# A change to a kernel

A Trainium2 kernel in raw Bass. Each change is traced through the code before it is run; then its result is given, and at the end why.

## The inputs

From the reference program:

~~~python
D_MODEL = 1024
BATCH = 1
SEQ = 256
DEPTH = 1
HEAD_DIM = 64
N_HEADS_MOBA = 8
N_HEADS_SB = 8
D_MOBA = N_HEADS_MOBA * HEAD_DIM
D_SB = N_HEADS_SB * HEAD_DIM
MOBA_BLOCK = 256
MOBA_TOP_K = 3
Q_CHUNK = 128
ROPE_THETA = 500000.0
ROPE_DIM = HEAD_DIM // 4
D_FF = 2816
FFN_RES = 0.5
EPS = 1e-6
D_IN = 3 * D_MOBA + 3 * D_SB + 2 * D_MODEL
NEG = -1e30
N_HEADS_FOX = 8
N_HEADS_DSA = 8
N_IDX_HEADS = 8
IDX_DIM = 64
TOPK_MAX = 256
Q_BLOCK = 128
N_BUCKETS = 32
MAX_DISTANCE = 128
NEG_INF = -1e30
FOX_W = N_HEADS_FOX * HEAD_DIM
DSA_W = N_HEADS_DSA * HEAD_DIM
IDX_Q_W = N_IDX_HEADS * IDX_DIM
IN_SPLITS = (FOX_W, FOX_W, FOX_W, N_HEADS_FOX,
             DSA_W, HEAD_DIM, HEAD_DIM,
             IDX_Q_W, IDX_DIM, N_IDX_HEADS,
             D_MODEL, D_MODEL)
IN_WIDTH = 3 * FOX_W + N_HEADS_FOX + DSA_W + 2 * HEAD_DIM + IDX_Q_W + IDX_DIM + N_IDX_HEADS + 2 * D_MODEL
_drawn_inputs = setup_inputs
def setup_inputs(seed=0):
    out = dict(first_inputs(seed))
    for name, value in second_inputs(seed + 1).items():
        if name != "x":
            out[name + "_2"] = value
    return out
def setup_inputs(seed=0):
    import zlib
    import numpy as np
    out = dict(_drawn_inputs(seed))
    spreads = {}
    factors = {'b_gate': 8.0,
     'ffn1_norm_2': 4.404,
     'mix_norm_2': 3.404,
     'b_forget_2': 41.151,
     'fox_q_norm_2': 8.0,
     'fox_k_norm_2': 8.0,
     'dsa_q_norm_2': 8.0,
     'dsa_k_norm_2': 8.0,
     'ffn2_norm_2': 7.235,
     'rel_bias_2': 3.108}
    for name, (base, spread) in spreads.items():
        noise = np.random.default_rng([zlib.crc32(name.encode()), seed]).standard_normal(out[name].shape)
        drawn = base * np.exp(spread * noise) if base else spread * noise
        out[name] = __import__('jax').numpy.asarray(drawn.astype(out[name].dtype))
    for name, factor in factors.items():
        out[name] = (out[name] * factor).astype(out[name].dtype)
    return out
~~~

## The kernel

This version passes the check below. Parts that the changes do not touch are left out, as marked.

~~~python
from contextlib import ExitStack
import concourse.bass as bass
from concourse import mybir
F32 = mybir.dt.float32
F32R = mybir.dt.float32r
I32 = mybir.dt.int32
ALU = mybir.AluOpType
ACT = mybir.ActivationFunctionType
AX_X = mybir.AxisListType.X
P = 128
SEQ = 256
DM = 1024
FF = 2816
HD = 64
NH = 8
HW = NH * HD
KC = DM // P
TT = SEQ // P
NB = 512
CH = 256
NCH = FF // CH
# ... lines 22 to 24 left out
SC = 384
SLOTS = 4
RAWS = 6
UNIT = 2048
DMAS = 2
WARM = (5, 3, 1)
FFN_UNITS = 2 * NCH + NCH
PROJ = 10
MIX_UNITS = 2 * PROJ + 4 + 4
BASE = {}
_n = 0
for _ph, _k in (("F0", FFN_UNITS), ("M0", MIX_UNITS), ("F1", FFN_UNITS),
                ("F2", FFN_UNITS), ("M1", MIX_UNITS), ("F3", FFN_UNITS)):
# ... lines 38 to 45 stand in the diff
NW = 208
def steps_of(phase):
    b = BASE[phase]
    if phase[0] == "F":
        s = [[b + 2 * c, b + 2 * c + 1] for c in range(NCH)]
        d = b + 2 * NCH
        return s + [[u for u in (d + i, d + i + 1) if u < d + NCH] for i in range(0, NCH, 2)]
    return [[b + 2 * j, b + 2 * j + 1] for j in range(MIX_UNITS // 2)]
PHASES = ("F0", "M0", "F1", "F2", "M1", "F3")
STEPS = [(ph, i, us) for ph in PHASES for i, us in enumerate(steps_of(ph))]
def next_units(phase, i):
    n = next(k for k, s in enumerate(STEPS) if s[:2] == (phase, i)) + 1
# ... lines 58 to 62 left out
def items_of(b):
    if b == 0:
        out = [(10, "TR", ("qa", 0)), (11, "TR", ("ka", 0)), (12, "TR", ("qa", 1)), (14, "TR", ("ka", 1))]
        out += [(t, "SM", ("moba", h)) for h, t in enumerate((13, 15, 16, 17, 19, 20, 21, 22))]
        out += [(18, "TR", ("qb", 0)), (23, "TR", ("kb", 0)), (24, "TR", ("qb", 1)), (26, "TR", ("kb", 1))]
        out += [(t, "SB", ("sb", h)) for h, t in enumerate((25, 27, 28, 30, 31, 33, 34, 36))]
    else:
        out = [(6, "TR", ("iq", 0)), (7, "TR", ("iq", 1)), (9, "TR", ("ik", 0)), (12, "CU", ())]
        out += [(t, "IX", h) for h, t in enumerate((10, 10, 11, 11, 12, 13, 13, 14))]
        out += [(16, "TR", ("fq", 0)), (17, "TR", ("dk", 0)), (18, "TR", ("fq", 1))]
        out += [(19, "TR", ("fk", 0)), (20, "TR", ("fk", 1))]
        out += [(t, "SM", ("fox", h)) for h, t in enumerate((21, 22, 23, 24, 25, 26, 27, 28))]
        out += [(29, "TR", ("dq", 0)), (30, "TR", ("dq", 1))]
        out += [(t, "SM", ("dsa", h)) for h, t in enumerate((31, 32, 33, 34, 35, 36, 37, 38))]
# ... lines 77 to 120 left out
C_ID, C_CAUSAL, C_PAST, C_ONE, C_LE, C_GE, C_ALL = 0, 128, 512, 896, 1024, 1152, 1280
def build(nc, a, out):
    ctx = ExitStack()
    with ctx:
        def sb(name, shape, dt=F32):
            return ctx.enter_context(nc.sbuf_tensor(name, shape, dt))
        def sem(name):
            return ctx.enter_context(nc.semaphore(name))
        banks = ctx.enter_context(nc.psum_tensor("banks", [P, 8, NB], F32))
        bank = [banks[:, i, :] for i in range(8)]
# ... lines 131 to 137 left out
        xT = sb("xT", [P, KC, 2, SEQ], F32R)
        xT_hi, xT_lo = xT[:, :, 0, :], xT[:, :, 1, :]
# ... lines 140 to 144 left out
        with hid:
            hT_hi = hid.enter_context(nc.sbuf_tensor("hT_hi", [P, FF // P, SEQ], F32R))
            hT_lo = hid.enter_context(nc.sbuf_tensor("hT_lo", [P, FF // P, SEQ], F32R))
        mix = ctx.enter_context(ExitStack())
        def mb(name, shape, dt=F32):
            return mix.enter_context(nc.sbuf_tensor(name, shape, dt))
# ... lines 151 to 155 left out
        rest = [mb(f"rest{i}", [P, 4, SEQ], F32R) for i in range(2)]
# ... lines 157 to 175 left out
        index, work = gate[:, 1, DM:DM + SC], gate[:, 0, DM:DM + SC]
# ... lines 177 to 192 left out
        rstd = cols(14)
# ... lines 194 to 217 left out
        gsil = [gate[:, 0, DM + t * CH:DM + (t + 1) * CH] for t in range(TT)]
        rstd_diag = gate[:, 0, 0:SEQ]
        rstd_rows = gate[:, 1, DM:DM + SEQ]
        low_part = gate[:, 0, DM:DM + NB].rearrange("p (a s) -> p a s", a=2)
        pair_rows = [gate[:, i, DM + NB:2 * DM].rearrange("p (a s) -> p a s", a=2) for i in range(2)]
# ... lines 223 to 230 left out
        lo_done = sem("lo_done")
        unit_used = sem("unit_used")
        tile_done = sem("tile_done")
# ... lines 234 to 244 left out
        gained = sem("gained")
        x_turned = sem("x_turned")
        xT_hi_done = sem("xT_hi_done")
        xT_lo_done = sem("xT_lo_done")
        squared = sem("squared")
        rstd_done = sem("rstd_done")
        silu_done = sem("silu_done")
        h_done = sem("h_done")
        h_turned = sem("h_turned")
        hT_hi_done = sem("hT_hi_done")
        hT_lo_done = sem("hT_lo_done")
        diag_done = sem("diag_done")
        rows_mm = sem("rows_mm")
        rows_copied = sem("rows_copied")
        pair_done = sem("pair_done")
        low_copied = sem("low_copied")
        pair_summed = sem("pair_summed")
        pair_scaled = sem("pair_scaled")
# ... lines 263 to 265 left out
        pair_lo = sem("pair_lo")
# ... lines 267 to 324 left out
        warm = hT_lo[:, 20:22, :]
# ... lines 326 to 328 left out
        ones = const[:, C_ONE:C_ONE + P]
# ... lines 330 to 334 left out
                 ("ffn1_w_gate_2", "ffn1_w_up_2", "ffn1_w_down_2"),
                 ("ffn2_w_gate_2", "ffn2_w_up_2", "ffn2_w_down_2")]
        branch_w = [("w_branch_moba", "w_branch_sb"), ("w_branch_a_2", "w_branch_b_2")]
        out_w = ["w_out", "w_out_2"]
        proj_at = [[512 * j for j in range(PROJ)],
                   [2184, None, 0, 512, 1024, 1544, 2768, 3280, 3792, 4304]]
        gains = ["ffn1_norm", "mix_norm", "ffn2_norm", "final_norm",
                 "ffn1_norm_2", "mix_norm_2", "ffn2_norm_2"]
        GAIN_OF = {"F0": 0, "M0": 1, "F1": 2, "Z": 3, "F2": 4, "M1": 5, "F3": 6}
        Q_FFN = [(0, 0), (0, 1), (1, 0), (1, 1)]
# ... lines 345 to 363 stand in the diff
                eng.wait_ge(tile_done, TILES[ph] + PROJ + 4 + q // 2 + 1)
            else:
                eng.wait_ge(unit_used, BASE[ph] + MIX_UNITS - 2 + 2 * (q // 2))
        def wait_chunk(eng, ph, j, tt):
            if tt == 0:
                eng.wait_ge(tile_done, TILES[ph] + j + 1)
            else:
                eng.wait_ge(unit_used, BASE[ph] + 2 * j + 2)
        def gate_half(t):
            return t[:].rearrange("p (k n) -> p k n", k=4)[:, :, 0:CH]
        def up_half(t):
            return t[:].rearrange("p (k n) -> p k n", k=4)[:, :, CH:2 * CH]
# ... lines 376 to 384 left out
        def rsqrt(eng, link, who, dst, src, n, mean):
            v, y, t = (z[:, 0:n] for z in newton[who])
            y0 = guess[who][:, 0:n]
            link(eng.tensor_scalar(v, src, mean, EPS, ALU.mult, ALU.add))
            link(eng.tensor_scalar(y0, v.bitcast(I32), -0.5, float(0x5F3759DF), ALU.mult, ALU.add))
            link(eng.tensor_scalar(v, v, -0.5, None, ALU.mult))
# ... lines 391 to 423 left out
        def _(sp):
# ... lines 425 to 427 left out
            def free(u):
                if u >= RAWS:
                    sp.wait_ge(unit_used, u - RAWS + 1)
# ... lines 431 to 455 left out
            for ph in PHASES:
                u0 = BASE[ph]
# ... lines 458 to 484 left out
            for q, (tt, n) in enumerate(Q_FFN):
                sp.wait_ge(gained, 4 * 7 + q + 1)
                sp.dma_start(out[0, tt * P:(tt + 1) * P, n * NB:(n + 1) * NB],
                             x[:, tt, n * NB:(n + 1) * NB]).then_inc(stored, 16)
            sp.wait_ge(stored, 16 * 4)
        @block.gpsimd
        def _(pool):
# ... lines 492 to 499 left out
            pool.memset(freq[:, 0:1], INV_FREQ[0]).then_inc(gained, 4)
# ... lines 501 to 511 left out
            for m in range(1, 7):
                if m >= 2:
                    pool.wait_ge(gain_in, 16 * (m - 1))
                    pool.wait_ge(gained, 4 * (5 if m == 5 else m - 1))
                pool.dma_start(gain[m % 2][:], a[gains[m]].partition_broadcast(P)).then_inc(gain_in, 16)
                if m == 1:
# ... lines 518 to 522 left out
                    pool.wait_ge(unit_used, BASE["F0"] + FFN_UNITS)
# ... lines 524 to 530 left out
                if m == 5:
                    pool.wait_ge(unit_used, BASE["F2"] + FFN_UNITS)
# ... lines 533 to 553 left out
            for h in range(NH):
                ends = cum_bias(h).rearrange("p (k s) -> p k s", k=3)[:, 0:3:2, :]
                pool.tensor_tensor(ends, ends,
                                   causal[:, 0:P].rearrange("p (o s) -> p o s", o=1).to_broadcast([P, 2, P]),
                                   ALU.add).then_inc(cum_masked, 1)
# ... lines 559 to 568 left out
            for h in range(NH):
# ... lines 570 to 572 left out
                pool.tensor_tensor(soft[h % 2][:, P:SC], sel[:, P:SC], toep[:, h, :], ALU.add).then_inc(bias_ready, 1)
        @block.scalar
        def _(act):
# ... lines 576 to 580 left out
            def split_hi(u):
                n = 4 * NW if u in (NARROW, NARROW + 1) else UNIT
                act.wait_ge(raw_in[u % RAWS], landed(u))
                if u >= SLOTS:
                    act.wait_ge(unit_used, u - SLOTS + 1)
                act.activation(w_hi[u % SLOTS][:, 0:n], raw[u % RAWS][:, 0:n], ACT.Copy).then_inc(hi_done, 1)
            def turned_hi(ph, qs):
                for q in qs:
                    tt, n = quarters(ph)[q]
                    act.wait_ge(x_turned, 4 * PREP_OF[ph] + q + 1)
                    act.activation(xT_hi[:, 4 * n:4 * n + 4, tt * P:(tt + 1) * P],
                                   bank[turn_banks(ph)[q]][:].rearrange("p (k t) -> p k t", k=4),
                                   ACT.Copy).then_inc(xT_hi_done, 1)
            def first_x_hi(j):
                act.wait_ge(x_turned, j + 1)
                for i in range(2):
                    k = 2 * j + i
                    ins = act.activation(xT_hi[:, k, :], bank[4 + j][:, i * SEQ:(i + 1) * SEQ], ACT.Copy,
                                         scale=gain_cols[:, k:k + 1])
                ins.then_inc(xT_hi_done, 1)
            def square(g, after):
                for tt in range(TT):
                    act.wait_ge(gained, after[tt])
                    if 2 * g + tt > 0:
                        act.wait_ge(squared, 2 * g + tt)
                    act.activation(gate[:, 0, 0:DM], x[:, tt, :], ACT.Square,
                                   accum_out=ss[:, 2 * g + tt:2 * g + tt + 1]).then_inc(squared, 1)
# ... lines 608 to 654 stand in the diff
                u0 = BASE[ph]
                if ph == "F0":
                    act.wait_ge(gain_copied, 1)
                    for u in range(2):
                        if u == 0:
                            first_x_hi(0)
                            first_x_hi(1)
                        else:
                            act.wait_ge(first_half[1], 16)
                            act.activation(gate_half(w_hi[1]), gate_half(raw[1]), ACT.Copy).then_inc(first_half_hi[1], 1)
                            first_x_hi(2)
                            first_x_hi(3)
                        act.wait_ge(raw_in[u], landed(u))
                        act.activation(up_half(w_hi[u]), up_half(raw[u]), ACT.Copy).then_inc(hi_done, 1)
                else:
                    turned_hi(ph, range(4))
                split_hi(u0 + 2)
# ... lines 672 to 688 stand in the diff
                    pair_round(ph, c, 1)
                    if c < NCH - 1:
                        split_hi(u0 + 6 + 2 * c)
                for s in range(NCH + 1, NCH + 6):
                    for u in next_units(ph, s):
                        split_hi(u)
                    if ph == "F0" and s == NCH + 1:
                        act.wait_ge(vrow_mm, 1)
                        act.activation(lag_rows, bank[1][0:NH, 0:SC], ACT.Copy).then_inc(vrow_sb, 1)
                    if ph == "F0" and s == NCH + 2:
# ... lines 699 to 701 left out
            def mixer(b):
                ph = ("M0", "M1")[b]
                g = GAIN_OF[ph]
                turned_hi(ph, range(4))
                split_hi(BASE[ph] + 2)
                squares(ph)
                act.preload_act_table_set("natural_log_exp_and_others")
                def r(tt):
                    return rstd[:, 2 * g + tt:2 * g + tt + 1]
                def evac(j, tts=(0, 1)):
                    def mv(dst, src, last=False):
                        ins = act.activation(dst, src, ACT.Copy, scale=r(tt))
                        if last:
                            ins.then_inc(evac_act, 1)
                    if j == 0:
                        act.wait_ge(rstd_done, g + 1)
# ... lines 718 to 739 left out
                def gate_rows(j):
# ... lines 741 to 743 left out
                    for tt in range(TT):
                        wait_chunk(act, ph, j, tt)
                        act.activation(gate[:, tt, (j - 6) * NB:(j - 5) * NB], bank[2 * (j % 2) + tt][:], ACT.Copy,
                                       scale=r(tt)).then_inc(gated, 1)
                def sum_rows(it):
                    act.wait_ge(scored, it.i + 1)
                    act.activation(ncum[:, 0:P], bank[4 + it.i % 2][0:NH, 0:P], ACT.Copy, scale=-1.0)
                    act.activation(ncum[:, P:SC], bank[4 + it.i % 2][0:NH, 0:SEQ], ACT.Copy, scale=-1.0).then_inc(read_a, 1)
                def turn(it):
# ... lines 753 to 755 left out
                    if name == "dk":
                        act.activation(dk_twice[:], S[:, 0:SEQ], ACT.Copy, scale=hg[:, 3:4]).then_inc(qk_hi, 1)
                        return
                    if name == "ik":
                        act.activation(ik_twice, S[:, 0:SEQ], ACT.Copy).then_inc(qk_hi, 1)
                        return
                    scale = scale_of(name)
# ... lines 763 to 781 left out
                def scale_probs(it):
# ... lines 783 to 785 left out
                    act.activation(e[:, P:SC], e[:, P:SC], ACT.Copy, scale=rowinv[:, k + 1:k + 2]).then_inc(scaled_a, 1)
                def finish_head(it):
# ... lines 788 to 790 left out
                    act.activation(y_cols[br][r, h // 2, :], head_bank(it)[r, 0:SEQ], ACT.Copy).then_inc(head_read, 1)
# ... lines 792 to 796 left out
                def guess_heads(k):
# ... lines 798 to 800 left out
                    act.activation(head_guess[:, c], head_guess[:, c], ACT.Exp, scale=-0.5).then_inc(heads_guessed, 1)
                def copy_turned(it):
# ... lines 803 to 805 left out
                    act.activation(probT[it.m % 2][:], head_bank(it)[:, 0:SC], ACT.Copy).then_inc(copied, 1)
# ... lines 807 to 815 left out
                def relu(it):
# ... lines 817 to 819 left out
                    act.activation(soft[it.ix % 2][:], bank[4 + it.i % 2][:, 0:SC], ACT.Relu,
                                   scale=HD ** -0.5).then_inc(read_a, 1)
                def y_round(br, n):
                    heads = [it for it in HEADS if it.b == b and branch_of(it) == br]
                    act.wait_ge(head_read, heads[4 * n + 3].m + 1)
                    if br == 1:
                        act.wait_ge(unit_used, BASE[ph] + 2 * PROJ)
# ... lines 827 to 829 left out
                    act.activation(yT_hi[br][:, k, :], y_cols[br][:, k, :], ACT.Copy).then_inc(y_hi, 1)
                for slot in range(LAST_SLOT):
# ... lines 832 to 876 left out
                    if b == 0 and slot == 13:
                        act.wait_ge(tri_in, 16)
                        act.activation(tri_r[:, P:2 * P], ones, ACT.Copy)
                        act.activation(tri_r[:, 0:P], tri_ge, ACT.Copy).then_inc(tri_done, 1)
# ... lines 881 to 892 left out
                for q, (tt, n) in enumerate(Q_MIX):
                    act.wait_ge(m_turned, 4 * b + q + 1)
                    act.activation(xT_hi[:, 4 * n:4 * n + 4, tt * P:(tt + 1) * P],
                                   bank[4 + q][:].rearrange("p (k t) -> p k t", k=4), ACT.Copy).then_inc(mT_hi, 1)
# ... lines 897 to 909 left out
        def _(dve):
# ... lines 911 to 915 left out
            def split_lo(u):
                n = 4 * NW if u in (NARROW, NARROW + 1) else UNIT
                dve.wait_ge(hi_done, u + 1)
                r = u % RAWS
                dve.tensor_tensor(w_lo[r][:, 0:n], raw[r][:, 0:n], w_hi[u % SLOTS][:, 0:n], ALU.subtract).then_inc(lo_done, 1)
            def residual(ph, q):
# ... lines 922 to 931 left out
                dve.tensor_tensor(xg[:, tt, c], x[:, tt, c], w, ALU.mult).then_inc(gained, 1)
            def turned_lo(ph, q):
                tt, n = quarters(ph)[q]
                dve.wait_ge(xT_hi_done, 4 * PREP_OF[ph] + q + 1)
                t = slice(tt * P, (tt + 1) * P)
                dve.tensor_tensor(xT_lo[:, 4 * n:4 * n + 4, t],
                                  bank[turn_banks(ph)[q]][:].rearrange("p (k t) -> p k t", k=4),
                                  xT_hi[:, 4 * n:4 * n + 4, t], ALU.subtract).then_inc(xT_lo_done, 1)
            def first_x_lo(j):
                dve.wait_ge(xT_hi_done, j + 1)
# ... lines 942 to 945 left out
                ins.then_inc(xT_lo_done, 1)
            def seam(ph):
# ... lines 948 to 952 left out
                if ph == "F0":
# ... lines 954 to 956 left out
                    dve.tensor_copy(gain_cols, bank[2][:, 0:KC]).then_inc(gain_copied, 1)
                    dve.wait_ge(gain_copied, 1)
                    for u in range(2):
# ... lines 960 to 968 left out
                        dve.tensor_tensor(up_half(w_lo[u]), up_half(raw[u]), up_half(w_hi[u]), ALU.subtract)\
                            .then_inc(lo_done, 1)
                    return
                order = ("r0", "r1", "r2", "l0", "l1", "r3", "l2", "l3") if quarters(ph) == Q_MIX else \
# ... lines 973 to 975 left out
            def rms(g):
                dve.wait_ge(squared, 2 * (g + 1))
                rsqrt(dve, link, 0, rstd[:, 2 * g:2 * g + 2], ss[:, 2 * g:2 * g + 2], 2, 1.0 / DM).then_inc(rstd_done, 1)
                dve.wait_ge(rstd_done, g + 1)
            def two_norms():
                r3, r4 = rstd[:, 6:8], rstd[:, 8:10]
                for tt in range(TT):
                    dve.wait_ge(squared, 6 + tt + 1)
                    dve.tensor_tensor(x[:, tt, :], x[:, tt, :], gain[1][:], ALU.mult).then_inc(gained, 2)
                dve.wait_ge(squared, 8)
                link(dve.tensor_scalar(mean_sq, ss[:, 6:8], 1.0 / DM, EPS, ALU.mult, ALU.add))
                link(dve.reciprocal(mean_sq, mean_sq))
                split_lo(BASE["F2"] + 3)
                dve.wait_ge(squared, 10)
                link(dve.tensor_tensor(ss[:, 8:10], ss[:, 8:10], mean_sq, ALU.mult))
                rsqrt(dve, link, 0, rstd[:, 6:10], ss[:, 6:10], 4, 1.0 / DM).then_inc(rstd_done, 1)
                dve.wait_ge(rstd_done, 4)
                dve.tensor_tensor(r4, r4, r3, ALU.mult).then_inc(rstd_done, 1)
                dve.wait_ge(rstd_done, 5)
            def scale_x():
# ... lines 996 to 1008 stand in the diff
                if ph == "F0":
                    dve.wait_ge(ident_in, 16)
                for tt in range(TT):
                    dve.tensor_scalar(rstd_diag[:, tt * P:(tt + 1) * P], ident, rstd[:, 2 * g + tt:2 * g + tt + 1],
# ... lines 1013 to 1034 stand in the diff
            def ffn(ph):
                u0 = BASE[ph]
                seam(ph)
                split_lo(u0 + 2)
                if ph == "F2":
                    two_norms()
# ... lines 1041 to 1058 stand in the diff
                for s in range(NCH + 1, NCH + 6):
                    for u in next_units(ph, s):
                        split_lo(u)
                    if ph == "F0" and s == NCH + 1:
                        angles()
                    if ph == "F2" and s == NCH + 1:
                        scale_x()
            def angles():
                dve.wait_ge(pos_in, 32)
                dve.wait_ge(freq_set, 1)
# ... lines 1069 to 1074 left out
                for part in (-6.28125, -0.0019350051879882812, -3.0199159819567953e-07):
                    link(dve.scalar_tensor_tensor(sinr, cosr, part, sinr, ALU.mult, ALU.add))
                link(dve.tensor_scalar(sinr, sinr, 3.1415925, -3.1415925, ALU.min, ALU.max))
                link(dve.scalar_tensor_tensor(cosr, sinr, -1.0, sinr, ALU.mult, ALU.max))
                dve.tensor_scalar(cosr, cosr, -1.0, 1.5707963267948966, ALU.mult, ALU.add).then_inc(ang_done, 1)
            def mixer(b):
                ph = ("M0", "M1")[b]
                g = GAIN_OF[ph]
                u0 = BASE[ph]
                seam(ph)
                split_lo(u0 + 2)
                rms(g)
                dve.wait_ge(const_in, 32)
                def rotate():
# ... lines 1089 to 1092 left out
                    for tt in range(TT):
# ... lines 1094 to 1102 left out
                        dve.tensor_tensor(x2, t[2], t[3], ALU.add).then_inc(rows_ready, 1)
                def mean_heads(k):
                    c = norm_part(k)
                    rows = head_sums[:, c][:, 0:16].rearrange("p (t h) -> p t h", t=TT)
# ... lines 1107 to 1148 left out
                def gate_rows(j):
                    for tt in range(TT):
# ... lines 1151 to 1153 left out
                        dve.scalar_tensor_tensor(gate[:, tt, (j - 6) * NB:(j - 5) * NB], bank[2 * (j % 2) + tt][:],
                                                 rstd[:, 2 * g + tt:2 * g + tt + 1], b_row[j % 2][:],
                                                 ALU.mult, ALU.add).then_inc(evac_dve, 1)
# ... lines 1157 to 1184 left out
                def sb_clamp(it):
# ... lines 1186 to 1191 left out
                    dve.tensor_tensor(s[:], bank[4 + it.i % 2][:, 0:SC], past, ALU.add).then_inc(read_d, 1)
# ... lines 1193 to 1228 left out
                def select(tt):
# ... lines 1230 to 1240 left out
                    dve.tensor_tensor(sel[:, c], sel[:, c], causal[:, c], ALU.add).then_inc(selected, 1)
                def turn_rest(it):
# ... lines 1243 to 1257 left out
                    scale = scale_of(name)
# ... lines 1259 to 1271 left out
                def merge(br, qs=range(4)):
                    for q in qs:
                        tt, n = Q_MIX[q]
                        if tt == 0:
                            dve.wait_ge(tile_done, TILES[ph] + PROJ + 2 * br + n + 1)
                        else:
                            dve.wait_ge(unit_used, BASE[ph] + 20 + 2 * br + n + 1)
# ... lines 1279 to 1352 left out
                def merged_lo(q):
# ... lines 1354 to 1356 left out
                    dve.tensor_tensor(xT_lo[:, 4 * n:4 * n + 4, t],
                                      bank[4 + q][:].rearrange("p (k t) -> p k t", k=4),
                                      xT_hi[:, 4 * n:4 * n + 4, t], ALU.subtract).then_inc(mT_lo, 1)
# ... lines 1360 to 1376 left out
            for q, (tt, n) in enumerate(Q_FFN):
                c = slice(n * NB, (n + 1) * NB)
                wait_quarter(dve, "F3", q)
                dve.scalar_tensor_tensor(x[:, tt, c], acc_bank("F3", tt, n)[:], half_rstd[:, tt:tt + 1], x[:, tt, c],
                                         ALU.mult, ALU.add).then_inc(gained, 1)
        @block.tensor
        def _(pe):
# ... lines 1384 to 1387 left out
            def rows(u, width, k4, col=0, n=NB):
                o = k4 * width + col
                return w_hi[u % SLOTS][:, o:o + n], w_lo[u % RAWS][:, o:o + n]
            def four(u, tt, dst, k0, first, last, n=NB, hi=xT_hi, lo=xT_lo):
                for k4 in range(4):
                    mh, ml = rows(u, n, k4, 0, n)
                    m = three(dst, lambda z, k=k0 + k4: z[:, k, tt * P:(tt + 1) * P], hi, lo, mh, ml,
                              first and k4 == 0, last and k4 == 3)
                return m
            def turn_x(ph, q):
                tt, n = quarters(ph)[q]
                pe.wait_ge(gained, 4 * (3 if ph == "F2" else GAIN_OF[ph]) + q + 1)
                for k in range(4):
                    ins = pe.transpose(bank[turn_banks(ph)[q]][:, k * P:(k + 1) * P],
                                       xg[:, tt, n * NB + k * P:n * NB + (k + 1) * P], ident)
                ins.then_inc(x_turned, 1)
# ... lines 1404 to 1407 left out
            def warm_up():
# ... lines 1409 to 1413 left out
                pe.transpose(bank[2][:, 0:KC], gain_rows, ident[0:KC, 0:KC]).then_inc(row_spread, 1)
# ... lines 1415 to 1425 left out
            def first_columns(hf, s):
                c = slice(s * CH, (s + 1) * CH)
                for term in range(3):
                    if term == 0 and s == 0:
                        pe.wait_ge(first_half_hi[hf], 1)
                    elif term == 0:
                        pe.wait_ge(hi_done, hf + 1)
                    elif term == 1 and s == 0:
                        pe.wait_ge(first_half_lo, hf + 1)
                    elif term == 1:
                        pe.wait_ge(lo_done, hf + 1)
                    for j in (2 * hf, 2 * hf + 1):
                        if term == 0:
                            pe.wait_ge(xT_hi_done, j + 1)
                        if term == 2:
                            pe.wait_ge(xT_lo_done, j + 1)
                        for tt in range(TT):
                            for k in (2 * j, 2 * j + 1):
                                mh, ml = rows(hf, NB, k - 4 * hf, s * CH, CH)
                                m = pe.matmul(bank[tt][:, c], (xT_lo if term == 2 else xT_hi)[:, k, tt * P:(tt + 1) * P],
                                              ml if term == 1 else mh, start=k == 0 and s == 0 and term == 0,
                                              stop=k == KC - 1 and s == 1 and term == 2)
                            if hf == 1 and s == 1 and term == 2 and j == 3 and tt == 0:
                                m.then_inc(tile_done, 1)
                if s == 1:
                    m.then_inc(unit_used, 1)
            def begin(ph, batch):
                if ph == "F0":
                    warm_up()
                    first_turn(0)
                    for _ in range(WARM[2]):
                        zeros()
                    first_columns(0, 0)
                    first_turn(1)
                    first_columns(0, 1)
# ... lines 1461 to 1538 stand in the diff
                            mh, ml = rows(u, DM, k, n * NB)
                            m = three(acc_bank(ph, tt, n)[:], lambda z: z[:, 2 * d + k, tt * P:(tt + 1) * P],
                                      hT_hi, hT_lo, mh, ml, d == 0 and k == 0, d == NCH - 1 and k == 1)
                        if d == NCH - 1 and q < 3:
                            m.then_inc(tile_done, 1)
# ... lines 1544 to 1550 stand in the diff
                ph = ("M0", "M1")[b]
                u0 = BASE[ph]
                if b == 0:
                    pe.wait_ge(const_in, 32)
                    pe.wait_ge(vrow_sb, 1)
                def score_bank(it):
                    if it.i >= 2:
                        was = FLAT[it.i - 2]
                        pe.wait_ge(read_sem(was), was.read)
                    return bank[4 + it.i % 2]
                def read_sem(was):
                    return read_d if was.reader == "d" else read_a
                def sum_rows(it):
# ... lines 1564 to 1566 left out
                    pe.matmul(S[0:NH, P:SEQ], lgf[:, 0:8], ones, start=True, stop=False)
                    pe.matmul(S[0:NH, P:SEQ], lgf[:, 8:16], tri_le, start=False, stop=True).then_inc(scored, 1)
                def turn(it):
# ... lines 1570 to 1575 left out
                    elif name == "iq":
                        pe.wait_ge(evac_act, 14)
                    elif name == "ik":
                        pe.wait_ge(evac_act, 16)
                    elif name == "dq":
# ... lines 1581 to 1584 left out
                    if name in ("dk", "ik"):
                        rows = dk_rows[:] if name == "dk" else xg[:, :, 640:768]
# ... lines 1587 to 1659 left out
                def project(j, hf, tt):
                    u = u0 + 2 * j + hf
                    pe.wait_ge(lo_done, u + 1)
                    n = NB if proj_at[b][j] is not None else NW
                    if j == 0:
                        pe.wait_ge(xT_lo_done, 4 * PREP_OF[ph] + quarters(ph).index((tt, hf)) + 1)
# ... lines 1666 to 1673 left out
                    if tt == 1:
                        m.then_inc(unit_used, 1)
                    elif hf == 1:
                        m.then_inc(tile_done, 1)
                def branch(br, q):
                    n, tt = divmod(q, 2)
                    u = u0 + 20 + 2 * br + n
                    pe.wait_ge(lo_done, u + 1)
# ... lines 1682 to 1685 left out
                    for k4 in range(4):
                        if q == 0 and k4 % 2 == 0:
                            pe.wait_ge(y_lo, 4 * b + 2 * br + k4 // 2 + 1)
                        mh, ml = rows(u, NB, k4)
                        m = three(bank[2 * n + tt][:], lambda z: z[:, k4, tt * P:(tt + 1) * P], yT_hi[br], yT_lo[br],
                                  mh, ml, k4 == 0, k4 == 3)
                    m.then_inc(unit_used if tt else tile_done, 1)
# ... lines 1693 to 1720 left out
                def output(n, hf, tt):
                    u = u0 + 24 + 2 * n + hf
                    pe.wait_ge(lo_done, u + 1)
                    pe.wait_ge(mT_lo, 4 * b + Q_MIX.index((tt, hf)) + 1)
                    m = four(u, tt, bank[2 * n + tt][:], 4 * hf, hf == 0, hf == 1)
                    if tt == 1:
                        m.then_inc(unit_used, 1)
                    elif hf == 1:
                        m.then_inc(tile_done, 1)
# ... lines 1730 to 1787 left out
~~~

## The check

Each version is built for the chip and then run in the instruction-level simulator with its race detector on. The run must end, and the outputs must be finite and agree with the reference within bounds. A version can fail by a data race, a semaphore race, a deadlock, NaN or inf, wrong values, a read of memory that it has not written, or a refusal by the build. The simulator fills memory that was never written with NaN and refuses most reads of bytes that still belong to an earlier tile.

## Change 1, to the kernel above

~~~diff
--- before.py
+++ after.py
@@ -38,8 +38,9 @@
     BASE[_ph] = _n
     _n += _k
 UNITS = _n
-TILES = {"F0": 0, "M0": 4, "F1": 20, "F2": 24, "M1": 28, "F3": 44}
-PAIRS = 2 * (NCH - 1)
+TILES = {"F0": 0, "M0": 4, "F1": 20, "F2": 23, "M1": 26, "F3": 42}
+FIRST = {"F0": 1, "F1": 0, "F2": 0, "F3": 0}
+PAIRS = {"F0": 0, "F1": 2 * NCH - 2, "F2": 4 * NCH - 2, "F3": 6 * NCH - 2}
 FFN_OF = {"F0": 0, "F1": 1, "F2": 2, "F3": 3}
 PREP_OF = {"F0": 0, "M0": 1, "F1": 2, "F2": 3, "M1": 4, "F3": 5}
 NARROW = BASE["M1"] + 2
@@ -345,19 +346,22 @@
         Q_MIX = [(0, 0), (1, 0), (0, 1), (1, 1)]
         PREV = dict(zip(PHASES[1:], PHASES))
         NEXT = dict(zip(PHASES, PHASES[1:]))
-        EARLY = {"M0": 1, "F1": 2, "F2": 1, "M1": 1, "F3": 2}
         def quarters(ph):
-            return Q_MIX if ph in ("F0", "F1", "F3") else Q_FFN
+            return Q_MIX if ph[0] == "F" else Q_FFN
+        def down_quarters(ph):
+            return quarters(NEXT[ph]) if ph in NEXT else Q_FFN
         def turn_banks(ph):
-            return [4, 5, 6, 7] if ph in ("F0", "F1", "F3") else [0, 1, 6, 7]
+            return {"M": [0, 1, 2, 3], "F": [0, 1, 4, 6] if ph == "F2" else [4, 5, 6, 7]}[ph[0]]
         def acc_bank(ph, tt, n):
-            return bank[2 + 2 * tt + n] if ph[0] == "F" else bank[2 * n + tt]
+            return bank[4 + 2 * tt + n] if ph[0] == "F" else bank[2 * n + tt]
         def pair_banks(c, p):
-            return (2 if c % 2 else 0) + (2 * p if c % 2 else 6 * p)
+            return 4 * (c % 2) + 2 * p
+        def pairs_before(ph, c):
+            return PAIRS[ph] + 2 * (c - FIRST[ph])
         def wait_quarter(eng, ph, q):
             if ph[0] == "F":
                 if q < 3:
-                    eng.wait_ge(tile_done, TILES[ph] + 1 + q + 1)
+                    eng.wait_ge(tile_done, TILES[ph] + FIRST[ph] + q + 1)
                 else:
                     eng.wait_ge(unit_used, BASE[ph] + FFN_UNITS)
             elif q % 2 == 0:
@@ -608,47 +612,45 @@
             def squares(ph):
                 g = GAIN_OF[ph]
                 if ph == "F2":
-                    square(3, (14, 16))
+                    square(3, (15, 16))
                     split_hi(BASE[ph] + 3)
                     square(4, (18, 20))
                 elif quarters(ph) == Q_MIX:
                     square(g, (4 * g + 3, 4 * g + 4))
                 else:
                     square(g, (4 * g + 2, 4 * g + 4))
-            def silu(ph):
+            def first_silu():
                 for tt in range(TT):
                     if tt == 0:
-                        act.wait_ge(tile_done, TILES[ph] + 1)
+                        act.wait_ge(tile_done, 1)
                     else:
-                        act.wait_ge(unit_used, BASE[ph] + 2)
-                    g = GAIN_OF[ph]
-                    act.activation(gsil[tt], bank[tt][:, 0:CH], ACT.Silu,
-                                   scale=rstd[:, 2 * g + tt:2 * g + tt + 1]).then_inc(silu_done, 1)
-            def hidden_hi(ph):
-                act.wait_ge(h_turned, FFN_OF[ph] + 1)
-                act.activation(hT_hi[:, 0:2, :], bank[6].rearrange("p (k t) -> p k t", k=2), ACT.Copy).then_inc(hT_hi_done, 1)
+                        act.wait_ge(unit_used, 2)
+                    act.activation(gsil[tt], bank[tt][:, 0:CH], ACT.Silu, scale=rstd[:, tt:tt + 1]).then_inc(silu_done, 1)
+            def first_hidden_hi():
+                act.wait_ge(h_turned, 1)
+                act.activation(hT_hi[:, 0:2, :], bank[2].rearrange("p (k t) -> p k t", k=2), ACT.Copy).then_inc(hT_hi_done, 1)
             def rstd_rows_in(ph):
                 act.wait_ge(rows_mm, FFN_OF[ph] + 1)
-                act.activation(rstd_rows, bank[7][:, 0:SEQ], ACT.Copy).then_inc(rows_copied, 1)
+                act.activation(rstd_rows, bank[3][:, 0:SEQ], ACT.Copy).then_inc(rows_copied, 1)
             def low(ph, c, p):
-                n = PAIRS * FFN_OF[ph] + 2 * (c - 1) + p
+                n = pairs_before(ph, c) + p
                 if p == 0:
-                    act.wait_ge(pair_done, (NCH - 1) * FFN_OF[ph] + c)
+                    act.wait_ge(pair_done, n // 2 + 1)
                 else:
                     act.wait_ge(unit_used, BASE[ph] + 2 * c + 2)
-                if n % PAIRS:
+                if n:
                     act.wait_ge(pair_summed, n)
                 else:
-                    act.wait_ge(h_done, 2 * FFN_OF[ph] + 2)
+                    act.wait_ge(h_done, 2)
                 b = pair_banks(c, p)
                 act.activation(low_part, banks[:, b:b + 2, SEQ:NB], ACT.Copy).then_inc(low_copied, 1)
             def pair_gate(ph, c, p):
-                n = PAIRS * FFN_OF[ph] + 2 * (c - 1) + p
+                n = pairs_before(ph, c) + p
                 act.wait_ge(pair_scaled, n + 1)
                 r = pair_rows[p][:, 0, :]
                 act.activation(r, r, ACT.Silu).then_inc(pair_silu, 1)
             def pair_round(ph, c, p):
-                n = PAIRS * FFN_OF[ph] + 2 * (c - 1) + p
+                n = pairs_before(ph, c) + p
                 act.wait_ge(pair_h, n + 1)
                 act.activation(hT_hi[:, 2 * c + p, :], pair_rows[p][:, 0, :], ACT.Copy).then_inc(pair_hi, 1)
             def ffn(ph):
@@ -672,17 +674,24 @@
                 squares(ph)
                 if ph != "F2":
                     split_hi(u0 + 3)
-                act.wait_ge(rstd_done, GAIN_OF[ph] + 1)
-                silu(ph)
-                split_hi(u0 + 4)
-                hidden_hi(ph)
-                split_hi(u0 + 5)
-                rstd_rows_in(ph)
-                split_hi(u0 + 6)
-                for c in range(1, NCH):
+                if ph == "F0":
+                    act.wait_ge(rstd_done, 1)
+                    first_silu()
+                    split_hi(u0 + 4)
+                    first_hidden_hi()
+                    split_hi(u0 + 5)
+                    rstd_rows_in(ph)
+                    split_hi(u0 + 6)
+                else:
+                    split_hi(u0 + 4)
+                for c in range(FIRST[ph], NCH):
                     low(ph, c, 0)
-                    pair_gate(ph, c, 0)
+                    if c > 0:
+                        pair_gate(ph, c, 0)
                     low(ph, c, 1)
+                    if c == 0:
+                        rstd_rows_in(ph)
+                        pair_gate(ph, c, 0)
                     pair_round(ph, c, 0)
                     pair_gate(ph, c, 1)
                     split_hi(u0 + 5 + 2 * c)
@@ -996,13 +1005,13 @@
                 for tt in range(TT):
                     ins = dve.tensor_scalar(x[:, tt, :], x[:, tt, :], rstd[:, 6 + tt:7 + tt], None, ALU.mult)
                 link(ins)
-            def hidden(ph):
+            def first_hidden():
                 for tt in range(TT):
-                    dve.wait_ge(silu_done, 2 * FFN_OF[ph] + tt + 1)
+                    dve.wait_ge(silu_done, tt + 1)
                     dve.tensor_tensor(hs[tt], bank[tt][:, CH:2 * CH], gsil[tt], ALU.mult).then_inc(h_done, 1)
-            def hidden_lo(ph):
-                dve.wait_ge(hT_hi_done, FFN_OF[ph] + 1)
-                dve.tensor_tensor(hT_lo[:, 0:2, :], bank[6].rearrange("p (k t) -> p k t", k=2),
+            def first_hidden_lo():
+                dve.wait_ge(hT_hi_done, 1)
+                dve.tensor_tensor(hT_lo[:, 0:2, :], bank[2].rearrange("p (k t) -> p k t", k=2),
                                   hT_hi[:, 0:2, :], ALU.subtract).then_inc(hT_lo_done, 1)
             def spread_rstd(ph):
                 g = GAIN_OF[ph]
@@ -1013,22 +1022,24 @@
                                       None, ALU.mult).then_inc(diag_done, 1)
                 link(dve.tensor_scalar(half_rstd, rstd[:, 2 * g:2 * g + 2], 0.5, None, ALU.mult))
             def pair_sum(ph, c, p):
-                n = PAIRS * FFN_OF[ph] + 2 * (c - 1) + p
+                n = pairs_before(ph, c) + p
                 dve.wait_ge(low_copied, n + 1)
-                if n % PAIRS == 0:
+                b = pair_banks(c, p)
+                dve.tensor_tensor(pair_rows[p], banks[:, b:b + 2, 0:SEQ], low_part, ALU.add).then_inc(pair_summed, 1)
+            def pair_scale(ph, c, p):
+                n = pairs_before(ph, c) + p
+                if c == FIRST[ph]:
                     dve.wait_ge(rows_copied, FFN_OF[ph] + 1)
-                b = pair_banks(c, p)
-                r = pair_rows[p]
-                dve.tensor_tensor(r, banks[:, b:b + 2, 0:SEQ], low_part, ALU.add).then_inc(pair_summed, 1)
                 dve.wait_ge(pair_summed, n + 1)
-                dve.tensor_tensor(r[:, 0, :], r[:, 0, :], rstd_rows, ALU.mult).then_inc(pair_scaled, 1)
+                r = pair_rows[p][:, 0, :]
+                dve.tensor_tensor(r, r, rstd_rows, ALU.mult).then_inc(pair_scaled, 1)
             def pair_hidden(ph, c, p):
-                n = PAIRS * FFN_OF[ph] + 2 * (c - 1) + p
+                n = pairs_before(ph, c) + p
                 dve.wait_ge(pair_silu, n + 1)
                 r = pair_rows[p]
                 dve.tensor_tensor(r[:, 0, :], r[:, 0, :], r[:, 1, :], ALU.mult).then_inc(pair_h, 1)
             def pair_rest(ph, c, p):
-                n = PAIRS * FFN_OF[ph] + 2 * (c - 1) + p
+                n = pairs_before(ph, c) + p
                 dve.wait_ge(pair_hi, n + 1)
                 k = 2 * c + p
                 dve.tensor_tensor(hT_lo[:, k, :], pair_rows[p][:, 0, :], hT_hi[:, k, :], ALU.subtract).then_inc(pair_lo, 1)
@@ -1041,18 +1052,27 @@
                 else:
                     rms(GAIN_OF[ph])
                 spread_rstd(ph)
-                if ph != "F2":
+                if ph == "F0":
                     split_lo(u0 + 3)
-                hidden(ph)
-                split_lo(u0 + 4)
-                hidden_lo(ph)
-                split_lo(u0 + 5)
-                for c in range(1, NCH):
-                    pair_sum(ph, c, 0)
+                    first_hidden()
+                    split_lo(u0 + 4)
+                    first_hidden_lo()
+                    split_lo(u0 + 5)
+                else:
+                    pair_sum(ph, 0, 0)
+                    pair_sum(ph, 0, 1)
+                    if ph != "F2":
+                        split_lo(u0 + 3)
+                for c in range(FIRST[ph], NCH):
+                    if c:
+                        pair_sum(ph, c, 0)
+                    pair_scale(ph, c, 0)
                     pair_hidden(ph, c, 0)
                     split_lo(u0 + 4 + 2 * c)
                     pair_rest(ph, c, 0)
-                    pair_sum(ph, c, 1)
+                    if c:
+                        pair_sum(ph, c, 1)
+                    pair_scale(ph, c, 1)
                     pair_hidden(ph, c, 1)
                     split_lo(u0 + 5 + 2 * c)
                     pair_rest(ph, c, 1)
@@ -1461,78 +1481,109 @@
                     first_columns(1, 0)
                     first_columns(1, 1)
                     return
-                turn_x(ph, EARLY[ph])
+                turn_x(ph, 1)
                 batch(0, 0)
-                for q in range(EARLY[ph] + 1, 4):
+                for q in range(2, 4):
                     turn_x(ph, q)
                 batch(0, 1)
                 batch(1, 0)
                 batch(1, 1)
-            def chunk_tile(ph, c, hf, tt):
-                m = four(BASE[ph] + 2 * c + hf, tt, bank[2 * (c % 2) + tt][:], 4 * hf, hf == 0, hf == 1)
-                if tt == 1:
-                    m.then_inc(unit_used, 1)
-                elif hf == 1:
-                    m.then_inc(tile_done, 1)
-            def first_chunk(ph, tt, hf):
-                pe.wait_ge(lo_done, BASE[ph] + hf + 1)
-                pe.wait_ge(xT_lo_done, 4 * PREP_OF[ph] + quarters(ph).index((tt, hf)) + 1)
-                chunk_tile(ph, 0, hf, tt)
-            def pair_chunk(ph, c, hf):
-                f = FFN_OF[ph]
-                u = BASE[ph] + 2 * c + hf
+            def pair_products(ph, c, hf, p, low):
+                u, b = BASE[ph] + 2 * c + hf, pair_banks(c, p)
+                for s in range(2):
+                    for k4 in range(4):
+                        k = 4 * hf + k4
+                        mh, ml = rows(u, NB, k4, s * CH + p * P, P)
+                        first = k == 0 and low == (c == 0)
+                        if low:
+                            m = pe.matmul(bank[b + s][:, 0:SEQ], ml, xT_hi[:, k, :], start=first, stop=False,
+                                          skip_group_check=c == 0)
+                        else:
+                            m = pe.matmul(bank[b + s], mh, xT[:, k].rearrange("p a s -> p (a s)"), start=first,
+                                          stop=k == KC - 1, skip_group_check=c == 0)
+                return m
+            def pair_free(ph, c, p):
+                if c >= FIRST[ph] + 2:
+                    pe.wait_ge(pair_summed, pairs_before(ph, c - 2) + p + 1)
+                elif c == 2 and p == 0:
+                    pe.wait_ge(h_done, 2)
+                elif c == 2:
+                    pe.wait_ge(hT_lo_done, 1)
+                if c == 2 and p == 1:
+                    pe.wait_ge(rows_copied, FFN_OF[ph] + 1)
+            def pair_chunk(ph, c):
+                u = BASE[ph] + 2 * c
                 pe.wait_ge(lo_done, u + 1)
                 for p in range(2):
-                    if hf == 0:
-                        if c >= 3:
-                            pe.wait_ge(pair_summed, PAIRS * f + 2 * (c - 3) + p + 1)
-                        elif c == 2 and p == 0:
-                            pe.wait_ge(h_done, 2 * f + 2)
-                        elif c == 2:
-                            pe.wait_ge(hT_lo_done, f + 1)
-                            pe.wait_ge(rows_copied, f + 1)
-                    b = pair_banks(c, p)
-                    for rest in ((False, True) if hf == 0 else (True, False)):
-                        for s in range(2):
-                            for k4 in range(4):
-                                k = 4 * hf + k4
-                                mh, ml = rows(u, NB, k4, s * CH + p * P, P)
-                                if rest:
-                                    m = pe.matmul(bank[b + s][:, 0:SEQ], ml, xT_hi[:, k, :], start=False, stop=False)
-                                else:
-                                    m = pe.matmul(bank[b + s], mh, xT[:, k].rearrange("p a s -> p (a s)"),
-                                                  start=k == 0, stop=k == KC - 1)
-                    if hf == 1 and p == 0:
-                        m.then_inc(pair_done, 1)
-                    if ph == "F2" and c == 1 and hf == 1 and p == 0:
-                        turn_hidden(ph)
+                    pair_free(ph, c, p)
+                    pair_products(ph, c, 0, p, False)
+                if c == 1 and ph != "F2":
+                    spread_rows(ph)
+                for p in range(2):
+                    m = pair_products(ph, c, 0, p, True)
                 m.then_inc(unit_used, 1)
-            def turn_hidden(ph):
-                f = FFN_OF[ph]
+                pair_second(ph, c)
+            def pair_second(ph, c):
+                pe.wait_ge(lo_done, BASE[ph] + 2 * c + 2)
+                for p in range(2):
+                    pair_products(ph, c, 1, p, True)
+                pair_products(ph, c, 1, 0, False).then_inc(pair_done, 1)
+                if c == 1 and ph == "F2":
+                    spread_rows(ph)
+                pair_products(ph, c, 1, 1, False).then_inc(unit_used, 1)
+            def first_pairs(ph):
+                u, x0 = BASE[ph], 4 * PREP_OF[ph]
+                turn_x(ph, 2 if ph != "F2" else 1)
+                if ph == "F2":
+                    turn_x(ph, 2)
+                pe.wait_ge(lo_done, u + 1)
+                pe.wait_ge(xT_hi_done, x0 + 2)
+                for p in range(2):
+                    if p:
+                        pe.wait_ge(gained, 4 * (3 if ph == "F2" else GAIN_OF[ph]) + 4)
+                    pair_products(ph, 0, 0, p, True)
+                turn_x(ph, 3)
+                pe.wait_ge(xT_lo_done, x0 + 2)
+                for p in range(2):
+                    m = pair_products(ph, 0, 0, p, False)
+                m.then_inc(unit_used, 1)
+                pe.wait_ge(lo_done, u + 2)
+                pe.wait_ge(xT_lo_done, x0 + 4)
+                pair_products(ph, 0, 1, 0, True)
+                pair_products(ph, 0, 1, 0, False).then_inc(pair_done, 1)
+                pair_products(ph, 0, 1, 1, False)
+                pair_products(ph, 0, 1, 1, True).then_inc(unit_used, 1)
+            def turn_hidden():
                 for tt in range(TT):
-                    pe.wait_ge(h_done, 2 * f + tt + 1)
+                    pe.wait_ge(h_done, tt + 1)
                     for k in range(2):
-                        ins = pe.transpose(bank[6][:, k * SEQ + tt * P:k * SEQ + (tt + 1) * P],
+                        ins = pe.transpose(bank[2][:, k * SEQ + tt * P:k * SEQ + (tt + 1) * P],
                                            hs[tt][:, k * P:(k + 1) * P], ident)
                 ins.then_inc(h_turned, 1)
-                pe.wait_ge(diag_done, 2 * f + 2)
-                pe.matmul(bank[7][:, 0:SEQ], ones, rstd_diag, start=True, stop=True).then_inc(rows_mm, 1)
+            def spread_rows(ph):
+                if ph == "F0":
+                    turn_hidden()
+                else:
+                    pe.wait_ge(pair_summed, PAIRS[ph] + 2)
+                pe.wait_ge(diag_done, 2 * FFN_OF[ph] + 2)
+                pe.matmul(bank[3][:, 0:SEQ], ones, rstd_diag, start=True, stop=True).then_inc(rows_mm, 1)
             def ffn(ph):
-                begin(ph, lambda tt, hf: first_chunk(ph, tt, hf))
+                if ph == "F0":
+                    begin(ph, None)
+                else:
+                    first_pairs(ph)
                 for c in range(1, NCH):
-                    pair_chunk(ph, c, 0)
-                    if c == 1 and ph != "F2":
-                        turn_hidden(ph)
-                    pair_chunk(ph, c, 1)
+                    pair_chunk(ph, c)
                 for d in range(NCH):
                     u = BASE[ph] + 2 * NCH + d
                     pe.wait_ge(lo_done, u + 1)
+                    if d < FIRST[ph]:
+                        pe.wait_ge(hT_lo_done, 1)
+                    else:
+                        pe.wait_ge(pair_lo, pairs_before(ph, d) + 2)
                     if d == 0:
-                        pe.wait_ge(hT_lo_done, FFN_OF[ph] + 1)
-                        pe.wait_ge(pair_summed, PAIRS * FFN_OF[ph] + PAIRS - 2)
-                    else:
-                        pe.wait_ge(pair_lo, PAIRS * FFN_OF[ph] + 2 * d)
-                    for q, (tt, n) in enumerate(Q_FFN):
+                        pe.wait_ge(pair_summed, pairs_before(ph, NCH - 1))
+                    for q, (tt, n) in enumerate(down_quarters(ph)):
                         if d == NCH - 1 and q == 3 and ph in NEXT:
                             turn_x(NEXT[ph], 0)
                         for k in range(2):
@@ -1544,7 +1595,7 @@
                     m.then_inc(unit_used, 1)
                     if ph == "F0" and d == 1:
                         pe.wait_ge(table_in, 32)
-                        pe.wait_ge(pair_summed, PAIRS - 1)
+                        pe.wait_ge(pair_summed, pairs_before(ph, NCH - 1) + 1)
                         pe.matmul(bank[1][0:NH, 0:SC], lgt[0:32, 0:NH], onehot, start=True, stop=True)\
                             .then_inc(vrow_mm, 1)
             def mixer(b):
~~~

### Trace

1. Hunks in order.
 - Constants: TILES for F2, M1 and F3 become 23, 26, 42. FIRST is new, and PAIRS becomes a per-phase base of 0, 20, 42, 64.
 - Banks: all F phases use Q_MIX. Turn banks are M: 0-3, F2: 0,1,4,6, others: 4-7. FFN accumulators are 4-7, pair banks are 4*(c%2)+2*p, and `wait_quarter` uses FIRST.
 - ACT: F2 square thresholds change to 15,16. silu and hidden survive for F0 only, in banks 0-2. rstd rows are read from bank 3. low, gate and round take new indices, and chunk 0 of F1-F3 goes through the pair path.
 - DVE: the hidden helpers are F0 only, `pair_sum` and `pair_scale` are split, and c=0 sums are hoisted.
 - PE: `begin`, `pair_products`, `pair_free`, `pair_chunk`, `first_pairs` and `spread_rows` are new or reshaped. The down loop uses `down_quarters` and new waits.

2. Counts. F0 gives tile_done 1 from `first_columns` and 3 from the down loop, so 4. M0 adds 16, giving 20. F1 adds 3 (no `first_chunk` now), giving 23. F2 gives 26, and M1 gives 42. All agree. Pairs: F0 has 10 chunks and so 20 pairs; F1 has 22, reaching 42; F2 reaches 64. pair_done is one per chunk: F1 c=0 has n=20 and waits for 11, while F0 made 10. This agrees.

3. F0, first chunks. c=1 writes banks 4-7, which held the turned x. `first_columns` in term 2 waits `xT_lo_done` up to 4, after DVE's reads. c=2 p=0 writes 0,1 behind `h_done` 2. c=2 p=1 writes 2,3 behind `hT_lo_done` 1 and `rows_copied` 1, covering the turned hidden in bank 2 and the rows in bank 3. c=3 waits pair_summed 1 and 2. Closed by those waits.

4. F0 down. At d=0, accumulators 4-7 overwrite c=9's banks. The wait is `pair_summed >= pairs_before(ph, 10)` = 18, so c=9 is summed. The vrow matmul into bank 1 waits 19, so c=10 p=0 is summed. The turn of M0's q=0 into bank 0 comes after pair_lo 20.

5. M0 seam. Turn banks are 0-3 and the j=0 projection uses banks 0 and 1. Does (tt=0, hf=0) overwrite a turned quarter? `project` waits xT_lo_done for index 0, which covers bank 0. The first write to bank 1 is tt=1, waiting for index 2 or 3, beyond quarter 1. Banks 2 and 3 serve j=1, after index 3 was waited. Closed.

6. Accumulation for c=0. `first = k == 0 and low == (c == 0)` puts start on the low product, over columns 0:256. By the Trainium skill's PSUM page, start clears the bits of the whole 2 KiB bank. The following high product therefore adds on columns 0:256 and overwrites on 256:512. For c>=1 the high product starts and low adds. The arithmetic holds, and each s has its own bank.

7. F1 seam. M0's outputs are in 0,1 (n=0) and 2,3 (n=1), residual order Q_MIX. `turn_x(ph, 2)` waits gained 4*2+3 = 11, so residuals 0-2 are done and banks 0,1 are free. p=1 waits gained 12, so bank 3 is free. The turned quarters sit in 4-7, away from the c=0 banks; c=1 writes them after `xT_lo_done` x0+4. Clean. Could it deadlock? DVE's order is r0 r1 r2 l0 l1 r3; r3 needs l1, which needs ACT's hi 2, which needs turn 1, already issued. No cycle. DVE then sums both c=0 pairs; spread waits pair_summed PAIRS+2 = 22, and ACT copies rows before gating. DVE's `pair_scale` waits rows_copied after its sums. No cycle either.

8. F2 seam. F1's accumulators by Q_MIX are banks 4, 6, 5, 7. Turn banks are 0, 1, 4, 6. q2 into bank 4 waits gained 15, after residual 0; q3 into bank 6 waits gained 16, after residual 1. Those two are ordered. q0 and q1 are turned into banks 0 and 1, and here c=0 p=0 also uses `pair_banks(0, 0)` = 0, banks 0 and 1.

9. Is anything waiting for DVE's reads of banks 0 and 1? Readers are ACT `turned_hi` and DVE `turned_lo`, which reads `bank[turn_banks(ph)[q]]` again. PE's waits before `pair_products(ph, 0, 0, 0, True)` are:
 - the gained waits in `turn_x(ph, 1)` and `turn_x(ph, 2)`, up to 15;
 - `lo_done` u+1;
 - `xT_hi_done` x0+2.
 gained 15 is residual r2. The printed DVE order for Q_MIX is "r0", "r1", "r2", "l0", "l1", "r3", so r2 precedes both low reads and says nothing of them. `xT_hi_done` x0+2 covers ACT only. It is also the very count that releases DVE's l1, which waits `4 * PREP_OF[ph] + q + 1` = x0+2.

10. Could `lo_done` u+1 cover them? `split_lo(u0 + 2)` is the first printed split after `seam`, so u0 belongs to the preceding stretch, fed by `next_units` of the previous phase. The last line of `next_units` and the start of `seam` are left out, but the printed placement gives no order after l1. The wait that would cover them, `pe.wait_ge(xT_lo_done, x0 + 2)`, stands after both low products and `turn_x(ph, 3)`. The gained 16 wait (r3, after l1) is inside `if p:`, so it guards only p=1.

11. Consequence: PE starts a matmul with start=True into bank 0, then bank 1, while DVE's `turned_lo` for q=0 and q=1 may still read them. The skill's PSUM page says that TensorE writing and VectorE reading one bank and quadrant together collide, and engines are independent without a semaphore. F1 and F3 do not share this, having turn banks 4-7.

12. Remaining places. F2's squares at 15 and 16 match Q_MIX (tt=0 complete at r2). F2's spread comes after c=1's pair_done, bank 3 behind pair_summed 44. c=1 into bank 4 and bank 6 follows `xT_lo_done` x0+4. M1 and F3 repeat steps 5 and 7. `low_part` reuse waits pair_summed n. No build fault shows in operands: shapes [P,2,256] match, GpSimd is not given PSUM.

13. Weighing: counts, accumulation and cycles close; one fault remains, the unordered F2 overwrite of banks 0 and 1 against DVE's low reads. The access pair is unordered in the program, and l1 is released by the same count as PE. Wrong values could follow, but the race detector should meet the overlap first. The forecast is a data race on PSUM.

Verdict before the run: it fails with a data race (chance of passing: 6 in 100).

### Result

The version failed with a data race.

~~~text
PsumBankConflict: PSUM bank conflict (core 0): PE WRITE(banks) and the earlier DVE READ(banks) both use PSUM bank 0, partitions 0-31, and nothing orders them: the earlier instruction is DVE instruction #526 and engine PE is only synchronized with DVE instructions through #525.
Prior Instruction I-3652 : DVE TensorTensor wait:S[xT_hi_done]>=13 out=[dt.float32r@xT_set+256:[[4096, 128], [512, 4], [1, 128]]] in=[dt.float32@banks_set:[[4096, 128], [1, 512]], dt.float32r@xT_set:[[4096, 128], [512, 4], [1, 128]]] op=AluOpType.subtract  update:S[xT_lo_done]++1
Current Instruction I-8021 :  PE Matmult wait:S[xT_hi_done]>=14 out=[dt.float32@banks_set:[[4096, 128], [1, 256]]] in=[dt.float32r@xT_set:[[4096, 128], [1, 256]], dt.float32r@w_lo4_set:[[2048, 128], [1, 128]]] start_tensor_calc=True stop_tensor_calc=False tile_size=(128, 128) tile_position=(0, 0) 
~~~

## Trying a fix

Steps 9 to 11 found this fault. DVE #526, waiting for `xT_hi_done` 13, is F2's first `turned_lo` reading bank 0; PE's starting matmul waits only for 14 and knows DVE through #525. F2 needs `xT_lo_done` x0 + 2, here 14, before its first low product, covering banks 0 and 1.

~~~diff
--- before.py
+++ after.py
@@ -1537,4 +1537,5 @@
                 if ph == "F2":
                     turn_x(ph, 2)
+                    pe.wait_ge(xT_lo_done, x0 + 2)
                 pe.wait_ge(lo_done, u + 1)
                 pe.wait_ge(xT_hi_done, x0 + 2)
~~~

The count 14 arrives only after DVE has read both turned quarters, so the starts in banks 0 and 1 follow those reads. Turns 0 and 1 are issued before the wait, and neither low split needs a later PE instruction in the printed code, so no cycle appears. No increment is added. The remaining risk is a second fault in M1, F3 or a left-out part that this stop hid. Chance of passing: 85 in 100.

The patched version passed the check.

In this run the detector reported no unordered access; the patched version was not run on a chip. The patch cures the fault and keeps the change. It gives up one overlap: F2's p=0 low products no longer run beside DVE's two reads. `turn_banks` may be another place to mend, by choosing banks that c=0 does not use; such banks would need their own order against F1's accumulators.

## Why change 1 failed

The deciding rule is from the Trainium skill's PSUM page: a TensorE write and a VectorE read of one bank and quadrant need an order. A wait for the other reader, ACT, does not give it. Before the change, `first_chunk` waited for `xT_lo_done` by quarter ahead of each first write to banks 0 and 1. By that page, if the two accesses met in time, a chip would raise `PSUM_COLLISION`, and the read could return wrong data.

The trace in hindsight. The forecast was right, and steps 8 to 11 decide it. Step 10 rested partly on left-out lines, the last line of `next_units` and the start of `seam`; the message settles that doubt for l0. It names bank 0, so the race of bank 1 against l1 is likely by the same lines and was not shown alone. The pass of the patched version, which adds one wait in F2, supports the checks that the trace closed for the other phases.

To carry over. When a pipeline's start is reordered so that a matmul runs before a wait that used to precede it, list every earlier access by another engine to the target PSUM bank in the same quadrants, and check that the order covers the last such access on each engine; a wait on one reader says nothing of another reader that the same count releases.
